# A change to a kernel

A Trainium2 kernel in raw Bass for eight cores. Each change is traced through the code before it is run; then its result is given, and at the end why.

## The inputs

From the reference program:

~~~python
D_MODEL = 1024
BATCH = 8
SEQ = 8192
DEPTH = 4
DEC_BATCH = 32
DEC_SEQ = 64
PAST_LEN = 4096
CHUNK = 64
E_CONV = 1024
G_CONV = 8
E_SGU = 1024
G_SGU = 8
SGU_HEAD = E_SGU // G_SGU
SGU_CHUNK = 128
CONV_W = 3
MIX_WIDTH = E_CONV + E_SGU
IN_COLS = 4 * E_CONV + 3 * E_SGU
EPS = 1e-6
kernel_name = "hymba_shortconv_sgu_streaming_step"
def setup_inputs(seed: int = 0) -> dict:
    key = jax.random.key(seed)
    ks = jax.random.split(key, 16)
    f32 = jnp.float32
    nrm = lambda k, shape, s: jax.random.normal(k, shape, f32) * s
    return {
        "x_prompt": nrm(ks[0], (BATCH, SEQ, D_MODEL), 1.0),
        "x_sample": nrm(ks[1], (DEC_BATCH, DEC_SEQ, D_MODEL), 1.0),
        "state_conv": nrm(ks[2], (DEPTH, DEC_BATCH, CONV_W - 1, E_CONV), 1.0),
        "norm_g": 1.0 + nrm(ks[3], (DEPTH, D_MODEL), 0.02),
        "w_in": nrm(ks[4], (DEPTH, D_MODEL, IN_COLS), D_MODEL ** -0.5),
        "conv_w": nrm(ks[5], (DEPTH, CONV_W, E_CONV), CONV_W ** -0.5),
        "sg_ln_g": 1.0 + nrm(ks[6], (DEPTH, E_SGU), 0.02),
        "sg_ln_b": nrm(ks[7], (DEPTH, E_SGU), 0.02),
        "sg_w": nrm(ks[8], (DEPTH, G_SGU, SGU_CHUNK, SGU_CHUNK), 0.5 * SGU_CHUNK ** -0.5),
        "sg_b": 1.0 + nrm(ks[9], (DEPTH, G_SGU, SGU_CHUNK), 0.1),
        "out_g_conv": 1.0 + nrm(ks[10], (DEPTH, E_CONV), 0.02),
        "out_g_sgu": 1.0 + nrm(ks[11], (DEPTH, E_SGU), 0.02),
        "w_out": nrm(ks[12], (DEPTH, MIX_WIDTH, D_MODEL), 0.5 * MIX_WIDTH ** -0.5),
        "final_g": 1.0 + nrm(ks[13], (D_MODEL,), 0.02),
    }
~~~

## The kernel

This version passes the check below. Parts that the changes do not touch are left out, as marked.

~~~python
import numpy as np
from contextlib import ExitStack
import concourse.bass as bass
import concourse.mybir as mybir
from concourse.bass_utils import run_bass_kernel_spmd
F32 = mybir.dt.float32
BF16 = mybir.dt.bfloat16
F16 = mybir.dt.float16
AF = mybir.ActivationFunctionType
ALU = mybir.AluOpType
D = 1024
DEPTH = 4
EPS = 1e-6
N_CORES = 8
# ... lines 15 to 17 left out
HT = 384
T = 2 * HT
NTB = 6
NSLOT = 8
NPAIR = 28
NOUT = 5
NUNIT = NPAIR + NOUT
# ... lines 25 to 31 stand in the diff
        self.last = {}
        self.dmas = []
    def __call__(self, *parts):
        return [(self, p) for p in parts]
    def note(self, eng, i, is_dma):
        if is_dma:
            self.dmas.append(i)
        else:
            self.last[eng] = i
    def users(self):
        got = set(self.last.values()) | set(self.dmas)
        return got if got else set(self.prev)
class Prog:
    ENGS = ("pe", "act", "dve", "pool", "sp")
# ... lines 46 to 52 left out
    def add(self, eng, fn, reads=(), writes=(), dma=None, ndma=1):
        i = len(self.ops)
        deps = set()
        for r in list(reads) + list(writes):
            if isinstance(r, tuple):
                deps |= r[0].prev
                r[0].note(eng, i, dma is not None)
        for r in reads:
            if r in self.lw:
                deps.add(self.lw[r])
        for w in writes:
            if w in self.lw:
                deps.add(self.lw[w])
            deps.update(self.rd.get(w, ()))
        deps.discard(i)
        for r in reads:
            self.rd.setdefault(r, []).append(i)
        for w in writes:
            self.lw[w] = i
            self.rd[w] = []
        op = dict(id=i, eng=eng, fn=fn, deps=deps, dma=dma, sig=None, need=False,
                  pos=len(self.eng_ops[eng]))
        if dma is not None:
            dma = dma + ("@sw" if eng == "pool" else "@hw")
            op["dma"] = dma
            self.dma_cnt[dma] = self.dma_cnt.get(dma, 0) + ndma
            op["sig"] = (dma, 16 * self.dma_cnt[dma])
        self.ops.append(op)
        self.eng_ops[eng].append(op)
        return i
    def finalize(self):
        for op in self.ops:
            waits = []
            for d in sorted(op["deps"]):
# ... lines 87 to 90 left out
                waits.append(d)
# ... lines 92 to 102 left out
    def emit(self, nc, sems):
        def run(e):
            def body(eng):
                waited = {}
                for op in self.eng_ops[e]:
# ... lines 108 to 114 left out
                    if op["dma"] is not None:
                        for ins in r:
                            ins.then_inc(sems[op["dma"]], 16)
                    elif op["need"]:
                        r.then_inc(sems[("eng", e)], 1)
# ... lines 120 to 129 left out
def build_nc(NT=64, DEPTH=DEPTH):
    nc = bass.Bass("TRN2", target_bir_lowering=False)
    def din(name, shape):
        return nc.dram_tensor(name, list(shape), F32, kind="ExternalInput").ap()
    def dout(name, shape):
        return nc.dram_tensor(name, list(shape), F32, kind="ExternalOutput").ap()
    TS = NSEQ_S * LS
    NBLK = NT + TS // 128
    NTI = NBLK // NTB
# ... lines 139 to 142 left out
    wd = din("wu", [DEPTH, NPAIR, 128, 2048])
    wod = din("wo", [DEPTH, 128, 32 * 512])
    cstd = din("cst", [128, C_TOT])
    gnd = din("gn", [2, D])
    sgwd = din("sg_w", [DEPTH, 128, 8, 128])
    sgbd = din("sg_b", [DEPTH, 1024])
    lngd = din("sg_ln_g", [DEPTH, D])
    lnbd = din("sg_ln_b", [DEPTH, D])
    yp = dout("yp", [NT * 128, D])
    ys = dout("ys", [TS, D])
    ncp = dout("ncp", [128, DEPTH * 8 * 2])
    ncs = dout("ncs", [128, DEPTH * 8 * 8])
    nvo = dout("nv", [DEPTH, TS, D])
    wsc = nc.dram_tensor("wsc", [DEPTH, NPAIR, 128, UW], F16, kind="Internal").ap()
    wos = nc.dram_tensor("wos", [DEPTH, 128, 32 * 512], BF16, kind="Internal").ap()
    xsc = nc.dram_tensor("xsc", [NBLK * 128, D], F32, kind="Internal").ap()
    xnsc = nc.dram_tensor("xnsc", [NBLK * 128, D], F16, kind="Internal").ap()
    cur = [(nc.sbuf_base + 63) // 64 * 64]
    def sb(name, shape, dtype, at=None):
# ... lines 162 to 180 stand in the diff
    sq_at = cur[0]
    SQ = sb("sq", [128, NSQ, 2, T], BF16)
    SQH = sb("sqh", [128, NSQ, 2 * T], F16, at=sq_at)
# ... lines 184 to 190 stand in the diff
    GN = sb("gnb", [128, 1024], F32)
    BNST = sb("bnst", [128, NTB, 2, 6], F32)
    MV = sb("mv", [128, NTB, 4], F32)
    RS = sb("rs", [128, 2, 8], F32)
    MH = sb("mh", [128, 8], F32)
    SS = sb("ss", [128, 8], F32)
    FT = sb("ft", [128, NF, 2 * FW], F32)
    assert cur[0] <= nc.sbuf_top, (cur[0], nc.sbuf_top)
    nc.alloc_sbuf_tensor("arena", [128, (cur[0] - nc.sbuf_base + 3) // 4], F32)
    PS = nc.alloc_psum_tensor("bank", [128, 8, 512], F32)[:]
    P = Prog()
    f_free = [(i, frozenset()) for i in range(NF)]
    def falloc():
        i, prev = f_free.pop(0)
        return Buf(i, FT[:, i, :], prev)
    def ffree(b):
        f_free.append((b.idx, frozenset(b.users())))
# ... lines 208 to 214 left out
    def cc(col):
        return CST[:, col:col + 1]
    steps = [(l, t) for l in range(DEPTH) for t in range(NTI)]
    NS = len(steps)
# ... lines 219 to 221 left out
    def out_chunks(u):
        c0 = (u - NPAIR) * 7
# ... lines 224 to 231 left out
    def emit_wload(n):
# ... lines 233 to 242 left out
        c0, nch = out_chunks(u)
# ... lines 244 to 249 left out
    def first_unit(n):
        u, sl = n, n % NSLOT
        if u < NPAIR:
            combos(WR[:, sl, :], wres(sl))
            P.add("sp", lambda eng: [eng.dma_start(out=wsc[0, u], in_=WR[:, sl, :])], reads=wres(sl),
                  writes=[f"wsc0_{u}"], dma=f"wst{sl}")
        else:
            c0, nch = out_chunks(u)
            P.add("sp", lambda eng: [eng.dma_start(out=wos[0, :, c0 * 512:(c0 + nch) * 512], in_=WRB[:, sl, 0:nch * 512])],
                  reads=wres(sl), writes=[f"wos0_{u}"], dma=f"wst{sl}")
    def raw_upto(n):
        while raw_next[0] < min(n, NUNIT):
# ... lines 262 to 266 left out
    prep = dict(layer=None, todo=[], pend=[], n=0)
    def prep_begin(l):
        prep.update(layer=l, todo=list(range(NPAIR)), pend=[])
    def prep_gain():
        l = prep["layer"]
        if l is None or not prep["pend"] or prep["pend"][0][2]:
# ... lines 273 to 287 stand in the diff
        if l is None:
            return
        if prep["pend"]:
            u, k, _ = prep["pend"].pop(0)
            res = [f"st{k}_{p}" for p in range(7)]
            combos(ST[:, k, :], res)
            P.add("sp", lambda eng, u=u, k=k: [eng.dma_start(out=wsc[l, u], in_=ST[:, k, :])], reads=res,
                  writes=[f"wsc{l}_{u}"], dma=f"stst{k}")
    def prep_fetch():
        l = prep["layer"]
        if l is not None and prep["todo"] and len(prep["pend"]) < NST:
            u = prep["todo"].pop(0)
            k = prep["n"] % NST
            prep["n"] += 1
# ... lines 302 to 310 stand in the diff
        c0, nch = out_chunks(u)
        P.add("pool", lambda eng: [eng.dma_start(out=wos[l, :, c0 * 512:(c0 + nch) * 512], in_=wod[l, :, c0 * 512:(c0 + nch) * 512])],
              writes=[f"wos{l}_{u}"], dma=f"wo{u}")
    def layer_loads(l):
        par = l % 2
        P.add("pool", lambda eng: [eng.dma_start(out=WMT[:, par, :, :], in_=sgwd[l])], writes=[f"wmt{par}"], dma=f"wmtl{par}")
    def bias_load(l):
        P.add("pool", lambda eng: [eng.dma_start(out=GBP, in_=sgbd[l:l + 1, :].broadcast_to([128, 1024]))],
              writes=["gbp"], dma="gbpl")
    def layer_prep(l):
        par = l % 2
        P.add("dve", lambda eng: eng.memset(WMT[64:128, par, :, 0:64], 0.0), reads=[f"wmt{par}"], writes=[f"wmt{par}"])
        for h in range(2):
            b = 6 + h
            P.add("pe", lambda eng, b=b, h=h: eng.matmul(
                PS[:, b, :], ONE1, WMT[:, par, h * 4:(h + 1) * 4, :], start=True, stop=True),
                reads=[f"wmt{par}", "one"], writes=[f"ps{b}"])
            for gi in range(4):
                g = h * 4 + gi
                P.add("dve", lambda eng, b=b, g=g, gi=gi: eng.scalar_tensor_tensor(
                    out=GBP[:, g * 128:(g + 1) * 128], in0=PS[:, b, gi * 128:(gi + 1) * 128],
                    scalar=cc(C_LNB + l * 8 + g), in1=GBP[:, g * 128:(g + 1) * 128], op0=ALU.mult, op1=ALU.add),
                    reads=[f"ps{b}", "cst", "gbp"], writes=[f"gbp"])
    def sample_loads(l):
        P.add("pool", lambda eng: [
            eng.dma_start(out=WMS[0:64, :, 0:64], in_=sgwd[l, 0:64, :, 0:64]),
            eng.dma_start(out=WMS[64:128, :, 64:128], in_=sgwd[l, 0:64, :, 0:64])],
            writes=["wms"], dma="wmsl", ndma=2)
    def gain_load(l, eng="pool"):
        P.add(eng, lambda eng: [eng.dma_start(out=GN, in_=gnd[l:l + 1, :].broadcast_to([128, 1024]))],
              writes=["gn"], dma="gnl")
    def src_rows(gb):
        return xp[gb * 128:(gb + 1) * 128, :] if gb < NT else xs[(gb - NT) * 128:(gb - NT + 1) * 128, :]
    def dst_rows(gb):
        return yp[gb * 128:(gb + 1) * 128, :] if gb < NT else ys[(gb - NT) * 128:(gb - NT + 1) * 128, :]
    def x_load(l, gb, eng="sp"):
        b = falloc()
        src = src_rows(gb) if l == 0 else xsc[gb * 128:(gb + 1) * 128, :]
        P.add(eng, lambda eng: [eng.dma_start(out=b.ap[:, 0:1024], in_=src)], reads=[f"xd{gb}"] if l else [],
              writes=b(0), dma=f"fl{b.idx}{eng}")
# ... lines 351 to 359 stand in the diff
        xap = b.ap[:, 0:1024]
        tap, tres = xt(k)
        P.add("act", lambda eng: eng.activation(out=tap, in_=xap, func=AF.Square, scale=1.0 / 32.0,
                                                accum_out=SS[:, si:si + 1]),
              reads=b(0), writes=tres + [f"ss{si}"])
        rsqrt(SS[:, si:si + 1], 1, f"ss{si}")
        return si
    def rms_gain(b, k, si, last=False):
        xap = b.ap[:, 0:1024]
        tap, tres = xt(k)
        out = xap if last else tap
# ... lines 371 to 385 stand in the diff
            P.add("sp", lambda eng, hf=hf: [eng.dma_start_transpose(
                out=XN[:, 2 * hf:2 * hf + 2, :, :].rearrange("p a k t -> p (a k) t"),
                in_=xnsc[r0 + hf * HT:r0 + (hf + 1) * HT, :])],
                reads=[f"xnd{t * NTB + hf * 3 + i}" for i in range(3)], writes=[f"xn{2 * hf}", f"xn{2 * hf + 1}"], dma=f"xnl{hf}")
    def xn_combos():
        for o, a, b, op in ((4, 2, 3, ALU.add), (2, 0, 2, ALU.subtract), (5, 4, 0, ALU.subtract), (6, 1, 5, ALU.subtract)):
            P.add("dve", lambda eng, o=o, a=a, b=b, op=op: eng.tensor_tensor(
                out=XN[:, o, :, :], in0=XN[:, a, :, :], in1=XN[:, b, :, :], op=op),
                reads=[f"xn{a}", f"xn{b}"], writes=[f"xn{o}"])
# ... lines 395 to 398 left out
    def product(it, p, bank, start):
        xo, wp = OPERAND[p]
        if it.kind == "v":
            i, sls = it.i, it.slots
            def mm(eng):
                ins = None
                for k in range(4):
                    ins = eng.matmul(PS[:, bank, :], XN[:, xo, k, i * 128:(i + 1) * 128], WR[:, sls[k], wp * 512:(wp + 1) * 512],
# ... lines 407 to 409 left out
        else:
            sl = it.slot
            def mm(eng):
                ins = None
                for k in range(4):
                    ins = eng.matmul(PS[:, bank, 0:HT], WR[:, sl, wp * 512 + k * 128:wp * 512 + (k + 1) * 128], XN[:, xo, k, :],
# ... lines 416 to 427 left out
        it.x, it.y, it.z = 3 * k, 3 * k + 1, 3 * k + 2
        it.n = 512 if it.kind == "v" else HT
        it.s = falloc()
# ... lines 431 to 454 left out
    def rest(it):
# ... lines 456 to 459 left out
        if it.kind == "v":
            it.d1, it.d2 = falloc(), falloc()
            out1 = it.d1.ap[:, 0:1024].rearrange("p (c t) -> p c t", c=2)
            it.out2, res1, it.res2 = it.d2.ap[:, 512:1024], it.d1(0), it.d2(1)
        else:
            it.d = falloc()
# ... lines 466 to 468 left out
        yz, y = PS[:, it.y:it.y + 2, 0:n], it.y
        s12 = it.s.ap[:, 0:2 * n].rearrange("p (c t) -> p c t", c=2)
        P.add("dve", lambda eng: eng.tensor_tensor(out=out1, in0=yz, in1=s12, op=ALU.add),
              reads=[f"ps{y}", f"ps{y + 1}"] + it.s(0, 1), writes=res1)
    carry = []
    def do_step(s):
        l, t = steps[s]
        par = l % 2
        ubase = s * NUNIT
# ... lines 478 to 484 stand in the diff
            if s == 0:
                raw_upto(u)
        items = []
        for i in range(3):
            it = Item()
            it.kind, it.i, it.slots = "v", i, [slot(k) for k in range(4)]
            it.release = [ubase + k for k in range(4)] if i == 2 else []
            it.need = 4
            items.append(it)
        for m in range(4):
            for q in range(4):
# ... lines 496 to 499 left out
                items.append(it)
# ... lines 501 to 507 left out
        def ln(it, which):
            b = it.d1 if which == 0 else it.d2
            tb = it.i + 3 * which
            gb = gb0 + tb
            rr = b(0) if which == 0 else b(0, 1)
            mvr = f"mv{tb}"
            for half in range(2):
                P.add("dve", lambda eng, half=half: eng.bn_stats(BNST[:, tb, half, :], b.ap[:, half * 512:(half + 1) * 512]),
                      reads=rr, writes=[f"bnst{tb}_{half}"])
            P.add("dve", lambda eng: eng.bn_aggr(MV[:, tb, 0:2], BNST[:, tb, :, :]),
                  reads=[f"bnst{tb}_0", f"bnst{tb}_1"], writes=[mvr])
            rsqrt(MV[:, tb, 1:2], 1, mvr)
            P.add("pool", lambda eng: eng.tensor_scalar(
                out=MV[:, tb, 2:3], in0=MV[:, tb, 0:1], scalar1=MV[:, tb, 1:2], scalar2=-1.0, op0=ALU.mult, op1=ALU.mult),
                reads=[mvr], writes=[mvr])
        def ln_apply(it, which):
            b = it.d1 if which == 0 else it.d2
            tb = it.i + 3 * which
            gb = gb0 + tb
            rr = b(0) if which == 0 else b(0, 1)
            mvr = f"mv{tb}"
            P.add("act", lambda eng: eng.activation(
                out=VN[:, tb, :], in_=b.ap[:, 0:1024], func=AF.Identity, scale=MV[:, tb, 1:2], bias=MV[:, tb, 2:3]),
                reads=rr + [mvr], writes=[f"vn{tb}"])
            if gb >= NT:
                P.add("act", lambda eng: eng.activation(
                    out=b.ap[:, 0:1024], in_=b.ap[:, 0:1024], func=AF.Identity, scale=MV[:, tb, 1:2], bias=MV[:, tb, 2:3]),
# ... lines 535 to 542 stand in the diff
        A = {}
        def a_gate_in(m):
            h, c = A[m]["h"], A[m]["c"]
            if mixed:
                ch = falloc()
                hv = pv(h)
                cv = pv(c)
                o = pv(ch, 0, FW)
                P.add("dve", lambda eng: eng.tensor_tensor(out=o[:, :, 2:514], in0=cv[:, :, 0:512], in1=hv[:, :, 0:512], op=ALU.mult),
                      reads=h(0, 1, 2, 3) + c(0, 1, 2, 3), writes=ch(0))
                for i in range(2):
                    P.add("dve", lambda eng, i=i: eng.tensor_tensor(
                        out=o[:, i, 514:778].rearrange("p (s c) -> p s c", s=NSEQ_S)[:, :, 2:66],
                        in0=cv[:, i, 512:768].rearrange("p (s c) -> p s c", s=NSEQ_S),
                        in1=hv[:, i, 512:768].rearrange("p (s c) -> p s c", s=NSEQ_S), op=ALU.mult),
                        reads=h(0, 1, 2, 3) + c(0, 1, 2, 3), writes=ch(1 + i))
                P.add("pool", lambda eng: eng.tensor_copy(o[:, :, 0:2], PST[:, l, 2 * m:2 * m + 2, :]), reads=[f"pst{l}_{m}"], writes=ch(3))
                for i in range(2):
                    c0 = (l * 8 + 2 * m + i) * 8
# ... lines 562 to 587 left out
        def a_tap(m, i):
            if i == 0:
                A[m]["acc"] = falloc()
            acc, ch = A[m]["acc"], A[m]["ch"]
# ... lines 592 to 597 left out
        def a_conv(m, i):
            acc, ch = A[m]["acc"], A[m]["ch"]
# ... lines 600 to 616 left out
        def square(y, k, i):
            P.add("act", lambda eng: eng.activation(out=SQ[:, k, i, :], in_=pv(y)[:, i, :], func=AF.Square),
                  reads=y(2 * i, 2 * i + 1), writes=[f"sq{k}_{i}"])
        def ycat(y, z, j, col):
            for i in (1, 0):
                P.add("dve", lambda eng, i=i: eng.scalar_tensor_tensor(
                    out=YC[:, j + i, :], in0=pv(y)[:, i, :], scalar=cc(col + i), in1=pv(z)[:, i, :], op0=ALU.mult, op1=ALU.mult),
                    reads=y(0, 1, 2, 3) + z(0, 1, 2, 3) + ["cst"], writes=[f"yc{j + i}"])
            ffree(y)
            ffree(z)
        def sq_add(m, base):
            k = [(base + i) % 4 for i in range(4)]
            for a, b in {1: ((0, 1),), 3: ((2, 3), (0, 2))}.get(m, ()):
                a, b = k[a], k[b]
                P.add("dve", lambda eng, a=a, b=b: eng.tensor_tensor(out=SQ[:, a, :, :], in0=SQ[:, a, :, :], in1=SQ[:, b, :, :], op=ALU.add),
                      reads=[f"sq{x}_{i}" for x in (a, b) for i in range(2)], writes=[f"sq{a}_0", f"sq{a}_1"])
            if m == 3:
# ... lines 634 to 648 stand in the diff
        def mix_mm(g):
            for hf, tbs in ((0, (0, 1, 2, 3)), (1, (4, 5))):
                def mm(eng, hf=hf, tbs=tbs):
                    ins = None
                    for tb in tbs:
                        wm = WMS[:, g, :] if gb0 + tb >= NT else WMT[:, par, g, :]
                        ins = eng.matmul(PS[:, 6 + hf, (tb % 4) * 128:(tb % 4 + 1) * 128], VN[:, tb, g * 128:(g + 1) * 128], wm,
                                         start=True, stop=True)
                    return ins
                P.add("pe", mm, reads=[f"vn{tb}" for tb in tbs] + [f"wmt{par}"] + (["wms"] if mixed else []),
                      writes=[f"ps{6 + hf}"])
        def mix_out(m, i):
            g = 2 * m + i
            if i == 0:
                B[m]["m"] = falloc()
# ... lines 664 to 666 left out
            def stt(out, in0, in1, rb):
                P.add("dve", lambda eng: eng.scalar_tensor_tensor(
                    out=out, in0=in0, scalar=cc(C_LNG + l * 8 + g), in1=in1, op0=ALU.mult, op1=ALU.add),
                    reads=rb + ["gbp", "cst"], writes=mb(2 * i, 2 * i + 1))
            bank = PS[:, 6:8, :].rearrange("p a c -> p (a c)")
            if not mixed:
                stt(o.rearrange("p (b t) -> p b t", b=6), bank[:, 0:768].rearrange("p (b t) -> p b t", b=6),
                    gp.unsqueeze(1).broadcast_to([128, 6, 128]), ["ps6", "ps7"])
            else:
                stt(o[:, 0:512].rearrange("p (b t) -> p b t", b=4), bank[:, 0:512].rearrange("p (b t) -> p b t", b=4),
                    gp.unsqueeze(1).broadcast_to([128, 4, 128]), ["ps6"])
                stt(o[:, 512:768].rearrange("p (b t) -> p b t", b=4), bank[:, 512:768].rearrange("p (b t) -> p b t", b=4),
# ... lines 679 to 720 stand in the diff
                if it.i == 2:
                    apply_next(0)
                elif it.i == 1 and carry:
                    carry.pop(0)()
            elif it.kind == "a":
                if m == 0 and it.q < 2:
                    apply_next(2 + 2 * it.q)
                elif it.q == 0:
                    silu(A[m - 1]["z"], 1)
                elif it.q == 1:
                    square(A[m - 1]["acc"], m - 1, 0)
                elif it.q == 3:
                    a_tap(m, 0)
            elif it.q == 0:
                silu(A[3]["z"] if m == 0 else B[m - 1]["z"], 1)
            elif m == 0:
# ... lines 737 to 739 left out
        def act_second(it):
            m = it.m
            if it.kind == "v":
                if it.i == 2:
                    apply_next(1)
                elif it.i == 0 and carry:
                    carry.pop(0)()
            elif it.kind == "a":
                if m == 0 and it.q < 2:
                    apply_next(3 + 2 * it.q)
                elif it.q == 0:
                    silu(A[m - 1]["z"], 0)
# ... lines 752 to 758 stand in the diff
                silu(A[3]["z"] if m == 0 else B[m - 1]["z"], 0)
            elif m == 0:
                square(A[3]["acc"], 3, 1)
            else:
                square(B[m - 1]["m"], m, 1)
        def vec_early(it):
# ... lines 765 to 767 left out
            elif it.kind == "a" and it.q == 0:
# ... lines 769 to 773 left out
            elif it.kind == "b" and it.q == 0:
# ... lines 775 to 778 left out
                else:
                    B[m] = {}
                    gate(B[m - 1]["u"], B[m - 1]["m"])
        def vec(it):
            m = it.m
# ... lines 784 to 825 stand in the diff
                    ycat(B[m - 1]["m"], B[m - 1]["z"], 8 + 2 * (m - 1), C_OGB + l * 8 + 2 * (m - 1))
        for it in items:
            if it.kind == "v":
                it.m = None
        prev = None
        for it in items:
            need(min(it.need + 2, NPAIR))
# ... lines 833 to 835 left out
            if prev is not None:
                last_sum(prev)
            vec_early(it)
            act_first(it)
            if prev is not None:
                last_product(prev)
            if it.kind == "a" and it.m == 0 and it.q == 0 and t == 0:
# ... lines 843 to 850 stand in the diff
            act_second(it)
            if it.kind == "a":
                A.setdefault(it.m, {})
            vec(it)
            rest(it)
            if it.kind == "a":
                A[it.m]["hcbz"[it.q]] = it.d
            elif it.kind == "b":
# ... lines 859 to 861 left out
        if t == 0 and l + 1 < DEPTH:
            prep_begin(l + 1)
        X = {}
        obank = [6, 7] + [3 - prev.x + i for i in range(3)] + [prev.x + i for i in range(3)]
        on = [0]
        blocks = [(h, 3 * g + i) for g in range(2) for h in range(2) for i in range(3)]
        obk = {}
        def o_mm(i, part):
            h, tb = blocks[i]
            bank = obank[on[0] % 8]
            on[0] += 1
            obk[(i, part)] = bank
            cs = [h * 16 + part * 8 + kk for kk in range(8)]
            def mm(eng):
                ins = None
                for kk, c in enumerate(cs):
                    sl = slot(NPAIR + c // 7)
                    ins = eng.matmul(PS[:, bank, :], YC[:, part * 8 + kk, tb * 128:(tb + 1) * 128],
                                     WRB[:, sl, (c % 7) * 512:(c % 7 + 1) * 512], start=(kk == 0), stop=(kk == 7))
                return ins
            P.add("pe", mm, reads=[f"yc{part * 8 + kk}" for kk in range(8)] +
                  sorted({f"w{slot(NPAIR + c // 7)}_{c % 7}" for c in cs}), writes=[f"ps{bank}"])
        def evac(i, part):
            h, tb = blocks[i]
            bank = obk[(i, part)]
            b = X[tb]
            xh = b.ap[:, h * 512:(h + 1) * 512]
            P.add("dve", lambda eng: eng.scalar_tensor_tensor(
                out=xh, in0=PS[:, bank, :], scalar=RS[:, part, tb:tb + 1], in1=xh, op0=ALU.mult, op1=ALU.add),
                reads=[f"ps{bank}", f"rs{part}"] + b(0), writes=b(0))
# ... lines 892 to 923 stand in the diff
            jobs.append((i, 1))
            if i + LEAD < 12:
                jobs.append((i + LEAD, 0))
        last_use = {}
        for jn, (i, part) in enumerate(jobs):
            for kk in range(8):
                last_use[NPAIR + (blocks[i][0] * 16 + part * 8 + kk) // 7] = jn
        for tb in range(4):
            X[tb] = x_load(l, gb0 + tb)
        for jn, (i, part) in enumerate(jobs):
            o_mm(i, part)
            for u in range(NPAIR, NUNIT):
                if last_use[u] == jn:
                    release_unit(ubase + u)
            if jn == 0:
# ... lines 939 to 945 left out
                    square(B[3]["m"], 0, k)
                ycat(B[3]["m"], B[3]["z"], 14, C_OGB + l * 8 + 6)
                sq_add(2, 1)
                sq_add(3, 1)
                for tb in range(4, NTB):
# ... lines 951 to 978 stand in the diff
            while carry:
                carry.pop(0)()
        if l + 1 < DEPTH:
            if t < NOUT:
                per = 1 if NTI >= NOUT else NOUT
                for u in range(t * per, min(NOUT, (t + 1) * per)):
                    cast_out(l + 1, NPAIR + u)
            if t == NTI - 2:
                layer_loads(l + 1)
            if mixed:
                assert not prep["todo"] and not prep["pend"]
# ... lines 990 to 993 left out
    def pre_out(tb):
        b, k, si = xb[tb]
        rms_gain(b, k, si)
        xn_store(k, tb)
        ffree(b)
    P.add("pool", lambda eng: eng.memset(ONES, 1.0 / 1024.0), writes=["ones"])
    P.add("pool", lambda eng: eng.memset(MH, -0.5), writes=["mh"])
    P.add("pool", lambda eng: eng.memset(ONE1, 1.0), writes=["one"])
    xb = [x_load(0, tb) for tb in range(2)]
    gain_load(0, "sp")
    xb += [x_load(0, tb) for tb in range(2, NTB + 2)]
# ... lines 1005 to 1019 stand in the diff
    bias_load(0)
    P.add("sp", lambda eng: [eng.dma_start(out=SST, in_=scd)], writes=["sst"], dma="scl")
    xn_combos()
    for s in range(NS):
        do_step(s)
    P.add("sp", lambda eng: [eng.dma_start(out=ncp, in_=PST.rearrange("p l j r -> p (l j r)"))],
          reads=[f"pst{l}_{m}" for l in range(DEPTH) for m in range(4)], dma="ncpst")
    P.add("sp", lambda eng: [eng.dma_start(out=ncs, in_=SNEW.rearrange("p l j r -> p (l j r)"))],
          reads=[f"snew{l}_{m}_{i}" for l in range(DEPTH) for m in range(4) for i in range(2)], dma="ncsst")
    P.finalize()
    with ExitStack() as es:
        sems = {}
        for i, s in enumerate(P.sem_names()):
# ... lines 1033 to 1040 left out
def make_in_maps(inputs, NT=64, n_cores=N_CORES):
    g = {k: np.asarray(v, dtype=np.float32) for k, v in inputs.items()}
    win, wout = g["w_in"], g["w_out"]
    depth = win.shape[0]
    wu = np.empty((depth, NPAIR, 128, 4, 512), np.float32)
    wk = win.reshape(depth, 2, 4, 128, 7168)
    QUART = ((0, 0), (1, 0), (1, 1), (0, 1))
    for k in range(4):
        for p, (kh, ch) in enumerate(QUART):
            wu[:, k, :, p, :] = wk[:, kh, k, :, 5120 + ch * 512:5632 + ch * 512]
    def pair(u, c0):
        for p, (kh, ch) in enumerate(QUART):
            blk = wk[:, kh, :, :, c0 + ch * 128:c0 + (ch + 1) * 128]
            wu[:, u, :, p, :] = blk.transpose(0, 2, 1, 3).reshape(depth, 128, 512)
    for m in range(4):
        for q, o in enumerate((0, 2048, 1024, 3072)):
            pair(4 + 4 * m + q, o + m * 256)
        for q, o in enumerate((4096, 6144)):
            pair(20 + 2 * m + q, o + m * 256)
    wo = wout.reshape(depth, 16, 128, 2, 512).transpose(0, 2, 3, 1, 4).reshape(depth, 128, 32 * 512)
    def chan(a):
# ... lines 1062 to 1068 stand in the diff
                  sg_w=np.ascontiguousarray(g["sg_w"].transpose(0, 3, 1, 2)),
                  sg_b=np.ascontiguousarray(g["sg_b"].reshape(depth, 1024)),
                  sg_ln_g=np.ascontiguousarray(g["sg_ln_g"]), sg_ln_b=np.ascontiguousarray(g["sg_ln_b"]))
    maps = []
    for c in range(n_cores):
        m = dict(shared)
        m["xp"] = np.ascontiguousarray(g["x_prompt"][c, :NT * 128])
        m["xs"] = np.ascontiguousarray(g["x_sample"][NSEQ_S * c:NSEQ_S * (c + 1)].reshape(NSEQ_S * LS, D))
        sc = g["state_conv"][:, NSEQ_S * c:NSEQ_S * (c + 1)].reshape(depth, NSEQ_S, 2, 8, 128)
        m["sc"] = np.ascontiguousarray(sc.transpose(4, 0, 3, 1, 2).reshape(128, depth * 64))
        maps.append(m)
    return maps
def unpack(r, depth=DEPTH):
    yp = r["yp"]
    ys = r["ys"].reshape(NSEQ_S, LS, D)
    ncp = r["ncp"].reshape(128, depth, 8, 2).transpose(1, 3, 2, 0).reshape(depth, 2, D)
    ncs = r["ncs"].reshape(128, depth, 8, NSEQ_S, 2).transpose(1, 3, 4, 2, 0).reshape(depth, NSEQ_S, 2, D)
    nv = r["nv"].reshape(depth, NSEQ_S, LS, D)
    return yp, ys, ncp, ncs, nv
def kernel(x_prompt, x_sample, state_conv, norm_g, w_in, conv_w, sg_ln_g, sg_ln_b,
# ... lines 1089 to 1094 left out
    res = run_bass_kernel_spmd(nc, in_maps, core_ids=list(range(N_CORES)))
# ... lines 1096 to 1109 left out
~~~

## The check

Each version is built for the chip and then run in the instruction-level simulator with its race detector on. The run must end, and the outputs must be finite and agree with the reference within bounds. A version can fail by a data race, a semaphore race, a deadlock, NaN or inf, wrong values, a read of memory that it has not written, or a refusal by the build. The simulator fills memory that was never written with NaN and refuses most reads of bytes that still belong to an earlier tile.

## Change 1, to the kernel above

~~~diff
--- before.py
+++ after.py
@@ -25,7 +25,7 @@
 UW = 3584
 C_CW, C_OGA, C_OGB, C_LNG, C_LNB = 0, 96, 128, 160, 192
 C_GAIN = 224
-C_TOT = 224 + 16 * DEPTH
+C_TOT = 224 + 16 * (DEPTH - 1)
 class Buf:
     def __init__(self, idx, ap, prev):
         self.idx, self.ap, self.prev = idx, ap, prev
@@ -162,19 +162,19 @@
         nbytes = int(np.prod(shape[1:])) * (4 if dtype == F32 else 2)
         off = cur[0] if at is None else at
         if at is None:
-            cur[0] += (nbytes + 63) // 64 * 64
+            cur[0] += (nbytes + 31) // 32 * 32
         return nc.alloc_sbuf_tensor_at(name, list(shape), dtype, offset=off)[:]
     NF = 8
-    FW = 784
+    FW = 778
     NSQ = 4
-    NST = 1
+    NST = 2
     ONES = sb("ones", [128, 8], BF16)
     ONE1 = sb("one", [128, 128], BF16)
     CST = sb("cst", [128, C_TOT], F32)
     PST = sb("pst", [128, DEPTH, 8, 2], F32)
     SST = sb("sst", [128, DEPTH * 8 * 8], F32)
     SNEW = sb("snew", [128, DEPTH, 8, 8], F32)
-    XT = sb("xtok", [128, 2, 1024], F16)
+    XT = sb("xtok", [128, 1024], F16)
     XN = sb("xn", [128, 7, 4, HT], F16)
     VN = sb("vn", [128, NTB, 1024], BF16)
     YC = sb("ycat", [128, 16, T], BF16)
@@ -184,7 +184,9 @@
     wr_at = cur[0]
     WR = sb("wring", [128, NSLOT, UW], F16)
     WRB = sb("wringb", [128, NSLOT, UW], BF16, at=wr_at)
+    st_at = cur[0]
     ST = sb("stage", [128, NST, UW], F16)
+    LNR = sb("lnrow", [128, NST, UW // 2], F32, at=st_at)
     WMT = sb("wmt", [128, 2, 8, 128], BF16)
     WMS = sb("wms", [128, 8, 128], BF16)
     GBP = sb("gbp", [128, 1024], F32)
@@ -273,15 +275,17 @@
             return
         u, k, _ = prep["pend"][0]
         prep["pend"][0] = (u, k, True)
-        c0 = C_GAIN + 16 * l
-        if u < 4:
-            io = ST[:, k, 0:2048].rearrange("p (a c) -> p a c", a=4)
-            gv = CST[:, c0:c0 + 16].rearrange("p (a k) -> p a k", a=4)[:, :, u:u + 1].broadcast_to([128, 4, 512])
-        else:
-            io = ST[:, k, 0:2048].rearrange("p (a c) -> p a c", a=16)
-            gv = CST[:, c0:c0 + 16].unsqueeze(2).broadcast_to([128, 16, 128])
-        res = [f"st{k}_{p}" for p in range(4)]
-        P.add("pool", lambda eng: eng.tensor_tensor(out=io, in0=io, in1=gv, op=ALU.mult), reads=res + ["cst"], writes=res)
+        c0 = C_GAIN + 16 * (l - 1)
+        for kh, (p0, p1) in enumerate(((0, 3), (1, 2))):
+            quad = ST[:, k, 0:2048].rearrange("p (a c) -> p a c", a=4)[:, p0:p1 + 1:p1 - p0, :]
+            for kk in range(4):
+                if u < 4 and kk != u:
+                    continue
+                io = quad if u < 4 else quad[:, :, kk * 128:(kk + 1) * 128]
+                col = c0 + p0 * 4 + kk
+                res = [f"st{k}_{p0}", f"st{k}_{p1}"]
+                P.add("act", lambda eng, io=io, col=col: eng.activation(out=io, in_=io, func=AF.Copy, scale=cc(col)),
+                      reads=res + ["cst"], writes=res)
     def prep_tick():
         prep_gain()
         l = prep["layer"]
@@ -302,9 +306,8 @@
             P.add("pool", lambda eng, u=u, k=k: [eng.dma_start(out=ST[:, k, 0:2048], in_=wd[l, u])],
                   writes=[f"st{k}_{p}" for p in range(7)], dma=f"stl{k}")
             prep["pend"].append((u, k, False))
-    def ticks():
-        prep_tick()
-        for _ in range(-(-(NPAIR + 1) // (3 * (NTI - 1))) - 1):
+    def prep_flush():
+        while prep["layer"] is not None and (prep["todo"] or prep["pend"]):
             prep_fetch()
             prep_tick()
     def cast_out(l, u):
@@ -351,9 +354,9 @@
         return b
     ss_n = [0]
     def xt(k):
-        if k < 2:
-            return XT[:, k, :], [f"xt{k}"]
-        return SQH[:, k - 2, 0:1024], [f"sq{k - 2}_0", f"sq{k - 2}_1"]
+        if k < 0:
+            return XT, ["xt"]
+        return SQH[:, k, 0:1024], [f"sq{k}_0", f"sq{k}_1"]
     def rms_sum(b, k):
         si = ss_n[0] % 8
         ss_n[0] += 1
@@ -371,15 +374,19 @@
         P.add("dve", lambda eng: eng.scalar_tensor_tensor(out=out, in0=xap, scalar=SS[:, si:si + 1], in1=GN,
                                                           op0=ALU.mult, op1=ALU.mult),
               reads=b(0) + [f"ss{si}", "gn"], writes=b(0) if last else tres)
-    def rms_scale(b, k, si):
+    def rms_scale(b, k, si, eng):
         xap = b.ap[:, 0:1024]
         tap, tres = xt(k)
-        P.add("pool", lambda eng: eng.tensor_scalar(out=tap, in0=xap, scalar1=SS[:, si:si + 1], scalar2=None, op0=ALU.mult),
-              reads=b(0) + [f"ss{si}"], writes=tres)
+        if eng == "act":
+            P.add("act", lambda eng: eng.activation(out=tap, in_=xap, func=AF.Copy, scale=SS[:, si:si + 1]),
+                  reads=b(0) + [f"ss{si}"], writes=tres)
+        else:
+            P.add("dve", lambda eng: eng.tensor_scalar(out=tap, in0=xap, scalar1=SS[:, si:si + 1], scalar2=None, op0=ALU.mult),
+                  reads=b(0) + [f"ss{si}"], writes=tres)
     def xn_store(k, gb):
         tap, tres = xt(k)
         P.add("sp", lambda eng: [eng.dma_start(out=xnsc[gb * 128:(gb + 1) * 128, :], in_=tap)],
-              reads=tres, writes=[f"xnd{gb}"], dma=f"xnst{k}")
+              reads=tres, writes=[f"xnd{gb}"], dma=f"xnst{k + 1}")
     def xn_load(t):
         r0 = t * T
         for hf in range(2):
@@ -478,7 +485,6 @@
         last_layer = l == DEPTH - 1
         mixed = t == NTI - 1
         gb0 = t * NTB
-        pre = l == 0 and t + 1 < NTI
         def slot(u):
             return (ubase + u) % NSLOT
         def need(u):
@@ -535,8 +541,8 @@
                     reads=rr + [mvr], writes=rr)
                 for gx, op in ((gbuf[0], ALU.mult), (gbuf[1], ALU.add)):
                     P.add("pool", lambda eng, gx=gx, op=op: eng.tensor_tensor(
-                        out=b.ap[:, 0:1024], in0=b.ap[:, 0:1024], in1=gx.ap[:, 0:1024], op=op),
-                        reads=rr + gx(0), writes=rr)
+                        out=b.ap[:, 0:1024], in0=b.ap[:, 0:1024], in1=gx[0], op=op),
+                        reads=rr + gx[1], writes=rr)
                 P.add("sp", lambda eng: [eng.dma_start(out=nvo[l, (gb - NT) * 128:(gb - NT + 1) * 128, :], in_=b.ap[:, 0:1024])],
                       reads=rr, dma=f"fs{b.idx}")
             ffree(b)
@@ -634,15 +640,16 @@
                 a = k[0]
                 P.add("dve", lambda eng: eng.tensor_tensor(out=SQ[:, a, 0, :], in0=SQ[:, a, 0, :], in1=SQ[:, a, 1, :], op=ALU.add),
                       reads=[f"sq{a}_0", f"sq{a}_1"], writes=[f"sq{a}_0"])
-        def rstd(part, bank, base):
+        def rstd(part, bank, base, col=0):
             def mm(eng):
                 ins = None
                 for tb in range(NTB):
-                    ins = eng.matmul(PS[:, bank, tb:tb + 1], SQ[:, base, 0, tb * 128:(tb + 1) * 128], ONES[:, 0:1],
+                    ins = eng.matmul(PS[:, bank, col + tb:col + tb + 1], SQ[:, base, 0, tb * 128:(tb + 1) * 128], ONES[:, 0:1],
                                      start=True, stop=True)
                 return ins
             P.add("pe", mm, reads=[f"sq{base}_0", "ones"], writes=[f"ps{bank}"])
-            P.add("dve", lambda eng: eng.tensor_copy(RS[:, part, 0:NTB], PS[:, bank, 0:NTB]),
+        def rstd_out(part, bank, col=0):
+            P.add("dve", lambda eng: eng.tensor_copy(RS[:, part, 0:NTB], PS[:, bank, col:col + NTB]),
                   reads=[f"ps{bank}"], writes=[f"rs{part}"])
             rsqrt(RS[:, part, 0:NTB], NTB, f"rs{part}")
         B = {}
@@ -679,42 +686,32 @@
                     gp[:, 0:64].unsqueeze(1).broadcast_to([128, 4, 64]), ["ps7"])
         gbuf = []
         if mixed:
+            prep_flush()
             for src in (lngd, lnbd):
-                b = falloc()
-                P.add("pool", lambda eng, b=b, src=src: [eng.dma_start(out=b.ap[:, 0:1024], in_=src[l:l + 1, :].broadcast_to([128, 1024]))],
-                      writes=b(0), dma=f"fl{b.idx}p")
-                gbuf.append(b)
+                k = len(gbuf)
+                P.add("pool", lambda eng, k=k, src=src: [eng.dma_start(out=LNR[:, k, 0:1024], in_=src[l:l + 1, :].broadcast_to([128, 1024]))],
+                      writes=[f"st{k}_{p}" for p in range(7)], dma=f"stl{k}")
+                gbuf.append((LNR[:, k, 0:1024], [f"st{k}_{p}" for p in range(7)]))
         xpre = {}
+        def pre_at(k):
+            return (gb0 + NTB + k, -1) if k >= 3 else (gb0 + 2 * NTB + k, k + 1)
+        def pre_ok(k):
+            return l == 0 and t + (1 if k >= 3 else 2) < NTI
         def pre_load(k):
-            if pre:
-                xpre[k] = x_load(0, gb0 + NTB + k)
+            if pre_ok(k):
+                xpre[k] = x_load(0, pre_at(k)[0])
         def pre_sum(k):
-            if pre:
-                xpre[k] = (xpre[k], rms_sum(xpre[k], k % 2))
+            if pre_ok(k):
+                xpre[k] = (xpre[k], rms_sum(xpre[k], pre_at(k)[1]))
         def pre_out(k):
-            if pre:
+            if pre_ok(k):
                 b, si = xpre[k]
-                rms_gain(b, k % 2, si)
-                xn_store(k % 2, gb0 + NTB + k)
-                ffree(b)
-        def late_load():
-            if l == 0 and t + 2 < NTI:
-                for k in range(2):
-                    xpre[6 + k] = x_load(0, gb0 + 2 * NTB + k)
-        def late_sum(k):
-            if l == 0 and t + 2 < NTI:
-                xpre[6 + k] = (xpre[6 + k], rms_sum(xpre[6 + k], k))
-        def late_out(k):
-            if l == 0 and t + 2 < NTI:
-                b, si = xpre[6 + k]
-                rms_gain(b, k, si)
-                xn_store(k, gb0 + 2 * NTB + k)
+                gb, xk = pre_at(k)
+                rms_gain(b, xk, si)
+                xn_store(xk, gb)
                 ffree(b)
         def apply_next(n):
             ln_apply(items[n // 2], n % 2)
-            if n == 5:
-                for b in gbuf:
-                    ffree(b)
         def act_first(it):
             m = it.m
             if it.kind == "v":
@@ -752,7 +749,8 @@
                 elif it.q == 1:
                     square(A[m - 1]["acc"], m - 1, 1)
                 elif it.q == 2:
-                    pre_sum(2 + m)
+                    if m > 0:
+                        pre_sum(2 + m)
                 else:
                     a_tap(m, 1)
             elif it.q == 0:
@@ -784,42 +782,42 @@
             if it.kind == "v":
                 if it.i > 0:
                     ln(items[it.i - 1], 1)
-                if it.i == 0:
-                    prep_fetch()
-                elif it.i == 1:
-                    while carry:
+                for _ in range(1 if it.i == 0 else len(carry)):
+                    if carry:
                         carry.pop(0)()
-                else:
-                    prep_gain()
             elif it.kind == "a":
                 if it.q == 0:
                     if m == 0:
                         ln(items[2], 1)
                 elif it.q == 1:
-                    pre_load(2 + m)
                     if m == 0:
-                        ticks()
+                        prep_tick()
                     if m > 0:
                         ycat(A[m - 1]["acc"], A[m - 1]["z"], 2 * (m - 1), C_OGA + l * 8 + 2 * (m - 1))
                 elif it.q == 2:
                     if m > 0:
                         sq_add(m - 1, 0)
                     a_gate_in(m)
+                    if m < 3:
+                        pre_load(3 + m)
                 else:
                     a_conv(m, 0)
-                    pre_out(2 + m)
+                    if m == 0:
+                        prep_fetch()
+                    else:
+                        pre_out(2 + m)
             elif it.q == 0:
                 mix_out(m, 0)
-                if m == 2:
+                if m == 1:
                     prep_fetch()
-                elif m == 3:
-                    prep_gain()
                 if m == 1:
                     sq_add(3, 0)
                 elif m > 1:
                     sq_add(m - 2, 1)
             else:
                 mix_out(m, 1)
+                if m == 1:
+                    rstd_out(0, 7, 256)
                 if m == 0:
                     ycat(A[3]["acc"], A[3]["z"], 6, C_OGA + l * 8 + 6)
                 else:
@@ -843,8 +841,8 @@
                 layer_prep(l)
             if it.kind == "b":
                 mix_mm(2 * it.m + it.q)
-                if it.m == 2 and it.q == 0:
-                    rstd(0, it.y, 0)
+                if it.m == 1 and it.q == 1:
+                    rstd(0, 7, 0, 256)
             sixth(it)
             if prev is not None:
                 last_grab(prev)
@@ -892,32 +890,32 @@
             if part == 0 or h == 0:
                 return
             gb = gb0 + tb
-            k = tb + 2 if tb < 4 else tb - 4
-            def final():
-                si = hold.pop(0)
-                rms_gain(b, k, si, last=True)
-                P.add("sp", lambda eng: [eng.dma_start(out=dst_rows(gb), in_=b.ap[:, 0:1024])], reads=b(0), dma=f"fs{b.idx}")
-                ffree(b)
-            def norm():
+            k = tb % 4
+            si = []
+            def total():
+                si.append(rms_sum(b, k))
+            def scale(eng):
                 if last_layer:
-                    hold.append(rms_sum(b, k))
-                    if later:
-                        later.pop(0)()
-                    later.append(final)
-                    return
-                rms_scale(b, k, rms_sum(b, k))
-                xn_store(k, gb)
+                    rms_gain(b, k, si[0], last=True)
+                    P.add("sp", lambda eng: [eng.dma_start(out=dst_rows(gb), in_=b.ap[:, 0:1024])], reads=b(0), dma=f"fs{b.idx}")
+                else:
+                    rms_scale(b, k, si[0], eng)
+                    xn_store(k, gb)
                 ffree(b)
             if not last_layer:
-                P.add("sp", lambda eng: [eng.dma_start(out=xsc[gb * 128:(gb + 1) * 128, :], in_=b.ap[:, 0:1024])],
-                      reads=b(0), writes=[f"xd{gb}"], dma=f"fs{b.idx}")
+                P.add("act", lambda eng: [eng.dma_start(out=xsc[gb * 128:(gb + 1) * 128, :], in_=b.ap[:, 0:1024])],
+                      reads=b(0), writes=[f"xd{gb}"], dma=f"fa{b.idx}")
             if tb < NTB - 2:
-                norm()
+                total()
+                if later:
+                    later.pop(0)("act")
+                later.append(scale)
             else:
-                carry.append(norm)
-                if last_layer and tb == NTB - 1:
-                    carry.append(lambda: later.pop(0)())
-        hold, later = [], []
+                if later:
+                    later.pop(0)("act")
+                carry.append(total)
+                carry.append(lambda: scale("dve"))
+        later = []
         LEAD = 4
         jobs = [(i, 0) for i in range(LEAD)]
         for i in range(12):
@@ -951,28 +949,37 @@
                     X[tb] = x_load(l, gb0 + tb)
                 if s + 1 < NS:
                     xn_load(steps[s + 1][1])
-                late_load()
+                for k in range(2):
+                    pre_load(k)
             if jn == LEAD - 1:
                 for k in range(LEAD - 1):
                     evac(k, 0)
-                rstd(1, obank[on[0] % 8], 1)
+            elif jn == LEAD:
+                bank = obank[on[0] % 8]
                 on[0] += 1
+                rstd(1, bank, 1)
                 evac(LEAD - 1, 0)
-            elif jn >= LEAD:
+                rstd_out(1, bank)
+            if jn >= LEAD:
                 evac(i, part)
             if part == 1:
-                if i in (1, 9):
-                    ticks()
-                elif i == 4:
+                if i in (0, 3, 8):
+                    prep_gain()
+                if i in (1, 4):
+                    prep_tick()
+                if i in (2, 5):
                     prep_fetch()
-                elif i == 8:
-                    prep_gain()
-                if i in (3, 4):
-                    late_sum(i - 3)
-                if i in (5, 6):
-                    late_out(i - 5)
-                if i == 6 and s + 1 < NS:
-                    xn_combos()
+                if i in (2, 3, 9):
+                    pre_sum({2: 0, 3: 1, 9: 2}[i])
+                if i in (3, 4, 10):
+                    pre_out({3: 0, 4: 1, 10: 2}[i])
+                if i == 5:
+                    pre_load(2)
+                if i == 6:
+                    while later:
+                        later.pop(0)("act")
+                    if s + 1 < NS:
+                        xn_combos()
                 if i == 1 and mixed and l + 1 < DEPTH:
                     bias_load(l + 1)
         if s + 1 == NS:
@@ -1005,15 +1012,17 @@
     P.add("sp", lambda eng: [eng.dma_start(out=CST, in_=cstd)], writes=["cst"], dma="cload")
     for n in range(NSLOT):
         emit_wload(n)
-    for tb in range(NTB + 2):
-        k = (2, 3, 4, 5, 0, 1, 2, 3)[tb]
+    for tb in range(NTB + 3):
+        k = (0, 1, 2, 3, -1, 0, 1, 2, 3)[tb]
         si = rms_sum(xb[tb], k)
         xb[tb] = (xb[tb], k, si)
         if tb > 0:
             pre_out(tb - 1)
+        if tb == 1:
+            xb.append(x_load(0, NTB + 2))
         if tb == NTB:
             xn_load(0)
-    pre_out(NTB + 1)
+    pre_out(NTB + 2)
     P.add("dve", lambda eng: eng.memset(WMS, 0.0), writes=["wms"])
     P.add("dve", lambda eng: eng.memset(PST, 0.0), writes=[f"pst{l}_{m}" for l in range(DEPTH) for m in range(4)])
     layer_loads(0)
@@ -1062,7 +1071,7 @@
         return a.reshape(-1, 128).T
     cst = np.concatenate([chan(g[k]) for k in ("conv_w", "out_g_conv", "out_g_sgu", "sg_ln_g", "sg_ln_b")], axis=1)
     gain = g["norm_g"].reshape(depth, 2, 4, 128)
-    gain = np.stack([gain[:, kh] for kh, ch in QUART], axis=1).transpose(3, 0, 1, 2).reshape(128, depth * 16)
+    gain = np.stack([gain[:, kh] for kh, ch in QUART], axis=1).transpose(3, 0, 1, 2).reshape(128, depth * 16)[:, 16:]
     cst = np.ascontiguousarray(np.concatenate([cst, gain], axis=1))
     shared = dict(wu=np.ascontiguousarray(wu.reshape(depth, NPAIR, 128, 2048)), wo=np.ascontiguousarray(wo), cst=cst,
                   gn=np.stack([g["norm_g"][0], g["final_g"]]),
~~~

### Trace

1. Hunks in order.
 - `C_TOT` loses 16 columns; `sb` rounds to 32 bytes.
 - `FW` becomes 778, `NST` 2, XT one row. `LNR` aliases `ST`.
 - `prep_gain` moves from pool to ACT, with per-quadrant columns. `ticks` goes and `prep_flush` arrives.
 - `xt` is renumbered (-1 = XT, 0..3 = SQ). `rms_scale` runs on ACT or DVE. Semaphore names are `xnst{k+1}`.
 - `gbuf` moves from FT buffers to LNR. `rstd` splits, with part 0 in bank 7 column 256.
 - Pre work is re-indexed and prep calls re-placed. `evac` uses `total`/`scale`, and the xsc store goes on the ACT queue (`fa`).
 - Startup handles nine blocks; the host drops layer 0 gains.

2. Space, in bytes per partition.
 - ones 32, one 256, CST 272*4 = 1088, PST 256, SST 1024, SNEW 1024: 3680.
 - XT 2048, XN 21504, VN 12288, YC 24576, SQ 12288: 76384.
 - WR 57344, ST 14336: 148064.
 - WMT 4096, WMS 2048, GBP 4096, GN 4096: 162400.
 - BNST 288, MV 96, RS 64, MH 32, SS 32: 162912.
 - FT 8*6224 = 49792: 212704.

 The Trainium skill (SBUF page) gives about 208 KiB usable, which is 212992, so 288 bytes remain. The old total was 208192. `nc.sbuf_base` and `nc.sbuf_top` are not printed, so this stays a small residual risk of refusal.

3. Does 32-byte rounding break the transpose destination? The skill's DMA page asks for 32-byte alignment. XN starts at a 64-aligned base plus 3680+2048 = 5728 = 32*179. Row slices are 768 bytes. Legal.

4. Does FW=778 hold the mixed halo? `o[:, i, 514:778]` is 264 = 4*66, ending exactly at 778. Other printed uses, those through `pv` apart, reach 1024 of 1556. `pv` is left out.

5. Are the gain columns right? For l=1, c0=224, and the host slice `[:,16:]` puts layer 1 first. l=3 ends at 224+48 = 272 = C_TOT. QUART gives kh=0 for p 0 and 3, kh=1 for p 1 and 2. The slices `0:4:3` and `1:3:1` select those. Column `p0*4+kk` is (p0,kk). For u<4 only kk=u runs, over 512 columns; otherwise 128-column blocks match `transpose(0,2,1,3)`. The scale is a [128,1] operand, which ACTIVATE takes. Values agree.

6. Stage bookkeeping. `prep_tick` calls `prep_gain` before popping `pend[0]`, so no ungained unit is stored. `prep_fetch` needs `len(pend)<2` and alternates k, so a pending slot is never refetched; the `st{k}_p` writes order it after the store. NTI = 66/6 = 11. Whatever remains of 28 units at t=10 is drained by `prep_flush` before any item. Later fetches find `todo` empty and the assert holds. Layer l+1 wsc stores thus precede the layer l+1 loads, which start only when this step's late units are released.

7. Does LNR overlap a live stage? LNR row k starts at 7168k bytes, as ST row k does, and uses 4096. Its load writes all seven `st{k}_p` names after the flush; pool readers name the same seven. The next layer's fetch waits for those reads. `stl{k}@sw` counts are serialized through the same names. No gap.

8. Bank 7. At b m=1 q=1, `mix_mm(3)` writes columns 0..255 of bank 7, then `rstd(0,7,0,256)` writes 256..261. Could a start flag spoil the mix data? The PSUM page says the flag clears bits, not data, and every matmul here is a complete group. `mix_out(1,1)` reads ps7 after the later PE write; matmuls complete in order, so mix_mm is covered. The mixed read stops at flattened 768. `rstd_out` follows, and `mix_mm(4)` writes ps7 only after it. SQ slot 0 was summed by `sq_add(3,0)` at m=1 q=0.

9. Output phase. jn=4 is (0,1): o_mm takes obank[4], rstd obank[5], then `evac(3,0)`, `rstd_out(1)`, `evac(0,1)`. RS part 1 is written before its first reader. `on` stays consistent; o_mm(4,0) takes obank[6].

10. Scratch collisions. i=3: total tb0 in SQ0. i=4: total tb1 in SQ1, scale tb0. i=5: tb2 in SQ2, scale tb1. i=6 drains tb2. Pre 0 uses SQ1 at i=2, stored at i=3, before tb1. Pre 1 uses SQ2 at i=3 and i=4, before tb2. At i=9 both tb3 and pre 2 square into SQ3. Is that lost data? The squares are discarded; only SS is kept. At i=10 scale tb3 writes SQ3 and stores, then `pre_out(2)` rewrites it, ordered by the `sq3` names. Both stores on `xnst4` are therefore serial.

11. Carry holds total4, scale4, total5, scale5. Next step: act_second v0, vec v0 (one), act_first v1, vec v1 (rest). Sum precedes scale each time. The last step drains the list.

12. Pre coverage. Startup stores blocks 0..8. Step 0 adds 9..11 (k=3..5, sums at m=1..3) before `xn_load(1)`, and 12..14. At t=9 k>=3 still runs while k<3 stops, so blocks 60..65 are complete. The ninth startup load comes after `pre_out(0)` frees a buffer.

13. Free buffers. X0..X5 plus pre 0,1 makes 8, as before. pre_load(2) at i=5 follows four frees. In the A phase two pre buffers overlap; acc, ch, b, z, two s and one pre make 7 near m=1 to m=2. The exact frees are left out, though the printed ones leave room. The old mixed gbuf pair is gone.

14. ACT-queue xsc store: it depends on the DVE evac through b(0), writes `xd{gb}`, and is noted in `b.dmas`, so both reload and buffer reuse wait for its full count. `fa{idx}` reuse is serial.

15. Forecast. The riskiest new access is the shared bank 7, closed by ps7 and PE order; the residual doubt is the 288-byte margin and unseen buffer frees. No fault was found, so the version is expected to pass.

Verdict before the run: it passes the check (chance of passing: 84 in 100).

### Result

The version passed the check.

## Why change 1 passed

A near version was refused by the build:

~~~text
AssertionError: SBUF tensor ft_68 at offset=179648 size=50176 overflows SBUF (229824 > 229376)
  line 1103, in kernel: nc = _get_nc(64)
  line 1049, in _get_nc: _NC_CACHE[NT] = build_nc(NT)
  line 199, in build_nc: FT = sb("ft", [128, NF, 2 * FW], F32)
  line 166, in sb: return nc.alloc_sbuf_tensor_at(name, list(shape), dtype, offset=off)[:]
~~~

From that version to this one:

~~~diff
--- before.py
+++ after.py
@@ -26,5 +26,5 @@
 C_CW, C_OGA, C_OGB, C_LNG, C_LNB = 0, 96, 128, 160, 192
 C_GAIN = 224
-C_TOT = 224 + 16 * DEPTH
+C_TOT = 224 + 16 * (DEPTH - 1)
 class Buf:
     def __init__(self, idx, ap, prev):
@@ -163,8 +163,8 @@
         off = cur[0] if at is None else at
         if at is None:
-            cur[0] += (nbytes + 63) // 64 * 64
+            cur[0] += (nbytes + 31) // 32 * 32
         return nc.alloc_sbuf_tensor_at(name, list(shape), dtype, offset=off)[:]
     NF = 8
-    FW = 784
+    FW = 778
     NSQ = 4
     NST = 2
@@ -276,5 +276,5 @@
         u, k, _ = prep["pend"][0]
         prep["pend"][0] = (u, k, True)
-        c0 = C_GAIN + 16 * l
+        c0 = C_GAIN + 16 * (l - 1)
         for kh, (p0, p1) in enumerate(((0, 3), (1, 2))):
             quad = ST[:, k, 0:2048].rearrange("p (a c) -> p a c", a=4)[:, p0:p1 + 1:p1 - p0, :]
@@ -486,5 +486,4 @@
         mixed = t == NTI - 1
         gb0 = t * NTB
-        pre = l == 0 and t + 1 < NTI
         def slot(u):
             return (ubase + u) % NSLOT
@@ -1073,5 +1072,5 @@
     cst = np.concatenate([chan(g[k]) for k in ("conv_w", "out_g_conv", "out_g_sgu", "sg_ln_g", "sg_ln_b")], axis=1)
     gain = g["norm_g"].reshape(depth, 2, 4, 128)
-    gain = np.stack([gain[:, kh] for kh, ch in QUART], axis=1).transpose(3, 0, 1, 2).reshape(128, depth * 16)
+    gain = np.stack([gain[:, kh] for kh, ch in QUART], axis=1).transpose(3, 0, 1, 2).reshape(128, depth * 16)[:, 16:]
     cst = np.ascontiguousarray(np.concatenate([cst, gain], axis=1))
     shared = dict(wu=np.ascontiguousarray(wu.reshape(depth, NPAIR, 128, 2048)), wo=np.ascontiguousarray(wo), cst=cst,
~~~

Space could most easily have broken: the change adds a second `ST` row of 7168 bytes per partition and returns only 2048 from `XT`. In the near version `ft` starts at 179648, takes 50176 and ends at 229824, which is 448 over the limit of 229376 in the message.

Three edits in this diff recover 608 bytes. `FW = 778` makes `FT` 49792 (384 less). `C_TOT = 224 + 16 * (DEPTH - 1)` saves 64. `(nbytes + 31) // 32 * 32` saves 32 on each of `ones`, `bnst`, `mv`, `mh` and `ss`, 160 in all. By this count `FT` starts at 179424 and ends at 229216, 160 bytes below the message's limit. The `FW` cut alone would not do.

The savings keep the kernel right. The widest halo, `o[:, i, 514:778]`, ends exactly at 778. The host slice `[:, 16:]` matches `c0 = C_GAIN + 16 * (l - 1)`, and gains are applied only to layers 1 to 3. `XN` still starts on a multiple of 32, as the Trainium skill's DMA page asks for a transpose.

The deciding rule is the allocator's limit, given by the message; the skill's SBUF page gives the same 224 KiB.

On a chip. No chip run of this version is shown, and a pass in the simulator leaves that open.

The trace in hindsight. The forecast was right. Step 2 decided it by adding the space in bytes; its total of 212704 is correct. Its margin, "so 288 bytes remain", is false. The message's offset of 179648, less 224 saved ahead of `FT` and less 162912, puts the first tensor at 16512, not 16384, so 160 remain below the message's limit. The pass settles that residual doubt.

Step 13 rested on left-out buffer frees: it says two pre buffers overlap, then counts one in its seven. The pass shows only that the build found enough buffers. The bank 7, scratch and pre-block counts in steps 8 to 12 agree with the printed code.

To carry over. When a change adds a buffer to a nearly full SBUF and trims others to pay for it, add every tensor in bytes with its rounding and the real base offset, then check that each trimmed width and shifted column index still covers its last use.
